# A change to a kernel

A Trainium2 kernel in Tile. Each change is traced through the code before it is run; then its result is given, and at the end why.

## The inputs

From the reference program:

~~~python
D_MODEL = 2048
BATCH = 1
SEQ = 256
DEPTH = 2
N_MIXERS = 4
ROPE_THETA = 500000.0
ROT_FRACTION = 4
NORM_EPS = 1e-6
NEG_INF = -1e30
Q_BLOCK = 128
MOBA_HEADS = D_MODEL // 128
MOBA_HEAD_DIM = 128
MOBA_BLOCK = 256
MOBA_TOPK = 3
MOBA_Q_CHUNK = 32
MLA_HEADS = D_MODEL // 128
MLA_Q_RANK = D_MODEL // 4
MLA_KV_RANK = D_MODEL // 4
MLA_NOPE_DIM = 128
MLA_ROPE_DIM = 64
MLA_V_DIM = 128
SWA_HEADS = D_MODEL // 64
SWA_KV_HEADS = SWA_HEADS // 8
SWA_HEAD_DIM = 64
SWA_WINDOW = 128
DIFF_HEADS = D_MODEL // 256
DIFF_HEAD_DIM = 128
D_FF = ((8 * D_MODEL // 3 + 255) // 256) * 256
CONV_WIDTH = 3
kernel_name = 'hybrid_moba_mla_swa_diff_convffn'
F32 = jnp.float32
~~~

The reference program's inputs, by name, type and shape:

~~~text
x: float32 [1, 256, 2048]
attn_norm: float32 [2, 2048]
ffn_norm: float32 [2, 2048]
moba_wq: float32 [1, 2048, 2048]
moba_wk: float32 [1, 2048, 2048]
moba_wv: float32 [1, 2048, 2048]
moba_gq: float32 [1, 128]
moba_gk: float32 [1, 128]
moba_wo: float32 [1, 2048, 2048]
mla_wq_a: float32 [1, 2048, 512]
mla_g_qa: float32 [1, 512]
mla_wq_b: float32 [1, 512, 3072]
mla_wkv_a: float32 [1, 2048, 576]
mla_g_kva: float32 [1, 512]
mla_wkv_b: float32 [1, 512, 4096]
mla_g_qn: float32 [1, 128]
mla_g_kn: float32 [1, 128]
mla_g_qr: float32 [1, 64]
mla_g_kr: float32 [1, 64]
mla_wo: float32 [1, 2048, 2048]
swa_wq: float32 [0, 2048, 2048]
swa_wk: float32 [0, 2048, 256]
swa_wv: float32 [0, 2048, 256]
swa_gq: float32 [0, 64]
swa_gk: float32 [0, 64]
swa_sinks: float32 [0, 32]
swa_wo: float32 [0, 2048, 2048]
diff_wq: float32 [0, 2048, 2048]
diff_wk: float32 [0, 2048, 2048]
diff_wv: float32 [0, 2048, 2048]
diff_gq: float32 [0, 128]
diff_gk: float32 [0, 128]
diff_lq1: float32 [0, 128]
diff_lk1: float32 [0, 128]
diff_lq2: float32 [0, 128]
diff_lk2: float32 [0, 128]
diff_g_sub: float32 [0, 256]
diff_wo: float32 [0, 2048, 2048]
ffn_w_gate: float32 [2, 2048, 5632]
ffn_w_up: float32 [2, 2048, 5632]
ffn_conv_w: float32 [2, 3, 5632]
ffn_conv_b: float32 [2, 5632]
ffn_w_down: float32 [2, 5632, 2048]
~~~

## The kernel

This version passes the check below. Parts that the changes do not touch are left out, as marked.

~~~python
import math
from contextlib import ExitStack
import numpy as np
import concourse.bass as bass
import concourse.tile as tile
from concourse import mybir
from concourse._compat import with_exitstack
F32 = mybir.dt.float32
F32R = mybir.dt.float32r
BF16 = mybir.dt.bfloat16
AF = mybir.ActivationFunctionType
ALU = mybir.AluOpType
PSUM = bass.MemoryType.PSUM
P = 128
S = 256
D = 2048
NT = S // P
KD = D // P
H = 16
DFF = 5632
NF = DFF // P
EPS = 1e-6
NEG = -1e30
MOBA_SCALE = 128 ** -0.5
MLA_SCALE = 192 ** -0.5
KVN = 288
C_AN, C_FN, C_GQA, C_GKVA, C_GQN, C_GKN, C_CW = 0, 32, 64, 68, 72, 73, 74
C_CB = C_CW + 6 * NF
C_END = C_CB + 2 * NF
T_MC, T_MS, T_LC, T_LS = 0, 64, 128, 256
T_END = 384
G_Q, G_K, G_QR, G_KR = 0, 128, 256, 320
G_END = 384
AHEAD_UNITS = 3
PAIRS = 3
AHEAD_PIECES = 4
WO_OPEN = 8
def halves(o):
    return o.rearrange("p (t s) -> p t s", t=2)
def woven(o):
    return o.rearrange("p t s -> p s t")
def unwoven(o):
    return o.rearrange("p (s t) -> p t s", t=2)
MLA_WEIGHTS = {"k": "mla_wkn", "q": "mla_wqn", "v": "mla_wv", "r": "mla_wqr"}
MLA_ORDER = [
# ... lines 46 to 48 left out
class Stream:
    def __init__(self, nc, raw_pool, part_pool, units, by_two):
        self.by_two = by_two
        self.nc, self.raw_pool, self.part_pool = nc, raw_pool, part_pool
        self.units = units
        self.pieces = [(u, i, n) for u, (_, k, n) in enumerate(units) for i in range(k)]
        self.raw, self.parts = {}, {}
        self.loaded = self.split_to = 0
    def load(self, upto):
        while self.loaded < min(upto, len(self.units)):
            u = self.loaded
            src, k, n = self.units[u]
            t = self.raw_pool.tile([P, 4 * 512], F32, name="raw")
            self.nc.sync.dma_start(t[:, : k * n], src)
            self.raw[u] = t
            self.loaded += 1
    def begin(self, load_x):
        ends = (2, 2, 3, 4, 6, 6, 8, 8, 10, 10, 13, 16)
        load_x(0, 1)
        at = 1
        for u in range(AHEAD_UNITS):
            src, k, n = self.units[u]
            self.raw[u] = t = self.raw_pool.tile([P, 4 * 512], F32, name="raw")
            for i in range(k):
                queue = self.nc.scalar if u == i == 0 else self.nc.sync
                queue.dma_start(t[:, i * n : (i + 1) * n], src[:, i * n : (i + 1) * n])
                end = ends[u * k + i]
                if end > at:
                    load_x(at, end)
                    at = end
        self.loaded = AHEAD_UNITS
    def split(self, upto):
        while self.split_to < min(upto, len(self.pieces)):
            i = self.split_to
            u, j, n = self.pieces[i]
            self.load(u + AHEAD_UNITS)
            k = 2 if i % 2 == 0 and self.by_two(i) else 1
            if i % 2 == 0:
                self.pair = [
                    self.part_pool.tile([P, 2 * 512], F32R, name=name) for name in ("whi", "wlo")
# ... lines 89 to 102 left out
            self.split_to += k
    def take(self, i):
        return self.parts.pop(i)
@with_exitstack
def trunk(ctx: ExitStack, tc: tile.TileContext, a, out):
    nc = tc.nc
    const = ctx.enter_context(tc.tile_pool(name="const", bufs=1))
    keep = ctx.enter_context(tc.tile_pool(name="keep", bufs=1))
    raw_pool = ctx.enter_context(tc.tile_pool(name="raw", bufs=AHEAD_UNITS))
    part_pool = ctx.enter_context(tc.tile_pool(name="parts", bufs=PAIRS))
    small = ctx.enter_context(tc.tile_pool(name="small", bufs=4))
    ps_acc = ctx.enter_context(tc.tile_pool(name="ps_acc", bufs=4, space=PSUM))
    ps_tp = ctx.enter_context(tc.tile_pool(name="ps_tp", bufs=2, space=PSUM))
    ps_sc = ctx.enter_context(tc.tile_pool(name="ps_sc", bufs=2, space=PSUM))
    ctx.enter_context(tc.manual_schedule())
    mm = nc.tensor.matmul
    def units_of(name, n=512):
        w = a[name]
        return [(w[u], w.shape[2] // n, n) for u in range(w.shape[0])]
    def grouped(name, per, g):
        return units_of(name)[g * per : (g + 1) * per]
# ... lines 124 to 132 left out
    for kind, g in MLA_ORDER:
# ... lines 134 to 136 left out
    units += units_of("ffn_down1")
    assert len(units) == 370
    def by_two(i):
        return 24 <= i < 4 * 48 or 4 * 196 <= i < 4 * 222
    ws = Stream(nc, raw_pool, part_pool, units, by_two)
    att = ExitStack()
    att_pool = att.enter_context(tc.tile_pool(name="att", bufs=2))
    xT = keep.tile([P, KD, S], F32, name="xT")
    par = const.tile([P, C_END], F32, name="par")
    ones = const.tile([P, 1], F32, name="ones")
    nc.gpsimd.memset(ones, 1.0)
    zeros = const.tile([P, 512], BF16, name="zeros")
    nc.vector.memset(zeros, 0.0)
    idle = ps_sc.tile([P, 512], F32, name="sc")
    for _ in range(10):
        mm(idle, zeros[:, :P], zeros, start=True, stop=True)
    warm = const.tile([P, 1], F32, name="warm")
    nc.scalar.activation(warm, ones, AF.Square)
    nc.sync.dma_start(par[:, :C_CW], a["par"][:, :C_CW])
    ws.begin(lambda j0, j1: nc.sync.dma_start(xT[:, j0:j1, :], a["xT"][:, j0:j1, :]))
    tab = const.tile([P, T_END], F32, name="tab")
    gains = const.tile([P, G_END], F32, name="gains")
    head_gain = const.tile([P, 2], F32, name="head_gain")
    turned_tab = const.tile([P, 2, 2 * NT, 32], F32, name="turned_tab")
    def load_constants():
        nc.sync.dma_start(par[:, C_CW:], a["par"][:, C_CW:])
        nc.sync.dma_start(tab, a["tab"])
        for off, name in (
            (G_Q, "moba_gq"), (G_K, "moba_gk"), (G_QR, "mla_g_qr"), (G_KR, "mla_g_kr"),
        ):
            src = a[name]
            n = src.shape[1]
            nc.sync.dma_start(
                gains[:, off : off + n],
                bass.AP(tensor=src.tensor, offset=src.offset, ap=[[0, P], [1, n]]),
            )
        for i, name in enumerate(("moba_gq", "moba_gk")):
            src = a[name]
            nc.sync.dma_start(
                head_gain[:, i : i + 1],
                bass.AP(tensor=src.tensor, offset=src.offset, ap=[[1, P], [1, 1]]),
            )
    def gained(dst, c, sn, rot, off):
        g = gains[:, off : off + rot]
        hf = rot // 2
        def over(s):
            return s[:, None, :].to_broadcast([P, NT, s.shape[1]])
        tc_ = tab[:, c : c + NT * rot].rearrange("p (t r) -> p t r", t=NT)
        ts_ = tab[:, sn : sn + NT * rot].rearrange("p (t r) -> p t r", t=NT)
        nc.vector.tensor_tensor(dst[:, :NT], tc_, over(g), op=ALU.mult)
        nc.vector.tensor_tensor(dst[:, NT:, :hf], ts_[:, :, :hf], over(g[:, hf:]), op=ALU.mult)
        nc.vector.tensor_tensor(dst[:, NT:, hf:], ts_[:, :, hf:], over(g[:, :hf]), op=ALU.mult)
    def moba_gains():
        nc.gpsimd.memset(head_gain[:32, :], 1.0)
        for i, off in enumerate((G_Q, G_K)):
            gained(turned_tab[:, i], T_MC, T_MS, 32, off)
    ident = const.tile([P, P], F32, name="ident")
    nc.gpsimd.memset(ident, 0.0)
# ... lines 195 to 198 left out
    mhalf = const.tile([P, 16], F32, name="mhalf")
    nc.gpsimd.memset(mhalf, -0.5)
    mask = const.tile([P, 3 * P], F32, name="mask")
# ... lines 202 to 209 left out
    def at(q, f, *args):
        side.setdefault(q, []).append((f, args))
    def first(q, f, *args):
        ahead.setdefault(q, []).append((f, args))
    def add(f, *args):
        quanta.append((f, args))
        return len(quanta) - 1
    def tok_major(state, lhs, kt, k_last, t_hi, t_lo, n):
        if kt == 0:
            state["acc"] = [ps_acc.tile([P, 512], F32, name="acc") for _ in range(NT)]
        src = lhs()
        def product(t, part):
            w = halves(t_lo if part == 1 else t_hi)[:, :, : n // 2]
            mm(
                state["acc"][t][:, :n], src[:, kt, t, int(part == 2)], woven(w),
                start=kt == 0 and part == 0, stop=kt == k_last and part == 2,
            )
# ... lines 227 to 232 left out
    def open_bank(state):
        state["acc"] = ps_acc.tile([P, 512], F32, name="acc")
    def feat_major(state, rhs, k0, k_last, first, t_hi, t_lo, n, half=0):
        if first and half == 0 and "acc" not in state:
            open_bank(state)
        src = rhs()
        o = state["acc"][:, half * S : (half + 1) * S]
        for k in range(n // P):
            kt = k0 + k
            w_hi, w_lo = t_hi[:, k * P : (k + 1) * P], t_lo[:, k * P : (k + 1) * P]
            hi, lo = (woven(src[:, kt, :, part]) for part in range(2))
            mm(o, w_hi, hi, start=first and k == 0, stop=False, skip_group_check=True)
            mm(o, w_hi, lo, start=False, stop=False, skip_group_check=True)
            mm(o, w_lo, hi, start=False, stop=kt == k_last, skip_group_check=True)
# ... lines 247 to 249 left out
        src = rhs()
# ... lines 251 to 262 left out
    class Norm:
        def __init__(self, gain_col, spread):
            self.gain_col, self.spread = gain_col, spread
            self.h, self.sq, self.kept = None, {}, None
        def high(self, j):
            if self.h is None:
                t = keep.tile([P, KD * 2 * S], F32R, name="h")
                self.h = t.rearrange("p (k t a s) -> p k t a s", k=KD, t=NT, a=2)
            g = par[:, self.gain_col + j : self.gain_col + j + 1]
            nc.scalar.activation(self.h[:, j, :, 0], halves(xT[:, j, :]), AF.Copy, scale=g)
        def low(self, j):
            g = par[:, self.gain_col + j : self.gain_col + j + 1]
            hi, lo = self.h[:, j, :, 0], self.h[:, j, :, 1]
            nc.vector.scalar_tensor_tensor(
                lo, halves(xT[:, j, :]), g, hi.bitcast(F32), op0=ALU.mult, op1=ALU.subtract
            )
        def scaled(self, j):
            self.high(j)
            self.low(j)
        def square(self, j):
            if j == 0:
                self.acc = small.tile([P, S], F32, name="nacc", bufs=1)
                nc.scalar.activation(self.acc, xT[:, j, :], AF.Square)
            else:
                self.sq[j] = small.tile([P, S], F32, name="nsq", bufs=3)
                nc.scalar.activation(self.sq[j], xT[:, j, :], AF.Square)
        def total(self, j):
            if j:
                nc.vector.tensor_tensor(self.acc, self.acc, self.sq.pop(j), op=ALU.add)
        def squares4(self, i):
            t = att_pool.tile([P, 4, S], F32, name=f"sq4{min(i, 1)}", bufs=1)
            nc.scalar.activation(t, xT[:, 4 * i : 4 * i + 4, :], AF.Square)
            if i == 0:
                self.acc4 = t
            self.sq4 = t
        def total4(self, i):
            if i < 4:
                nc.vector.tensor_tensor(self.acc4, self.acc4, self.sq4, op=ALU.add)
                return
            self.acc = small.tile([P, S], F32, name="nacc", bufs=1)
            nc.vector.tensor_reduce(
                out=self.acc, in_=self.acc4.rearrange("p k s -> p s k"), op=ALU.add,
                axis=mybir.AxisListType.X,
            )
        def plan(self, q, j):
            at(q, self.high, j)
            at(q, self.square, j)
            at(q + 1, self.low, j)
            at(q + 1, self.total, j)
        def now(self, j):
            self.high(j)
            self.square(j)
            self.low(j)
            self.total(j)
        def sums(self):
            self.rstd = column_rstd(self.acc, 1.0 / D, self.kept)
        def rows(self):
            self.rstd_b = spread_rows(self.rstd) if self.spread else None
    def column_rstd(acc, inv_n, kept=None):
        st = ps_tp.tile([P, 512], F32, name="tp")
        for t in range(NT):
            mm(st[:, t : t + 1], acc[:, t * P : (t + 1) * P], ones, start=True, stop=True)
        ms = small.tile([P, NT], F32, name="ms")
        nc.vector.tensor_scalar(ms, st[:, :NT], inv_n, EPS, op0=ALU.mult, op1=ALU.add)
        r = small.tile([P, NT], F32, name="rstd")
        nc.gpsimd.tensor_tensor(r, ms, mhalf[:, :NT], op=ALU.pow)
        if kept is not None:
            for f, o in kept:
                nc.vector.tensor_scalar(o, ms, EPS / (f * f), None, op0=ALU.mult)
        return r
    def spread_rows(r):
        pb = ps_tp.tile([P, 512], F32, name="tp")
        for t in range(NT):
            nc.tensor.transpose(
                pb[:, t * P : (t + 1) * P], r[:, t : t + 1].to_broadcast([P, P]), ident
            )
        rb = small.tile([P, S], F32, name="rstd_b", bufs=1)
        nc.scalar.copy(rb, pb[:, :S])
        return rb
    def residual(state, j, half):
        x = halves(xT[:, j, :])
        for i in range(2) if half is None else (half,):
            acc = unwoven(state["acc"][:, i * S : (i + 1) * S])
            nc.vector.tensor_tensor(x, x, acc, op=ALU.add)
    def store(j):
        nc.sync.dma_start(out[:, j, :], xT[:, j, :])
    class Heads:
        def __init__(self, state, n_heads, dh, tabs, scale, gain, factor=1.0, eps=None):
            self.eps = eps
            self.state, self.n, self.dh = state, n_heads, dh
            self.tabs, self.scale, self.gain, self.factor = tabs, scale, gain, factor
        def evac(self):
            n, dh = self.n, self.dh
            if dh == P:
                self.x = att_pool.tile([P, NT, n, dh], F32, name="qk", bufs=2)
# ... lines 358 to 367 left out
        def squares(self):
            self.sq = att_pool.tile([P, NT * self.n, self.dh], F32, name="sq", tag="ro1", bufs=1)
            nc.scalar.activation(self.sq, self.x.rearrange("p t n d -> p (t n) d"), AF.Square)
        def squared(self):
            n = NT * self.n
            self.ms = small.tile([P, 16], F32, name="hms")[:, :n]
            nc.vector.tensor_reduce(
                out=self.ms, in_=self.sq, op=ALU.add, axis=mybir.AxisListType.X
            )
        def sums(self):
# ... lines 378 to 391 left out
            self.r = small.tile([P, 16], F32, name="hr" if self.dh == P else "rr")[:, :n]
            nc.gpsimd.tensor_tensor(self.r, self.ms, mhalf[:, :n], op=ALU.pow)
        def inverse(self):
            n = NT * self.n
            self.inv = small.tile([P, 16], F32, name="hinv", bufs=2)[:, :n]
            nc.vector.reciprocal(self.inv, self.r)
        def over(self, other, i0):
            r = self.r.rearrange("p (t n) -> p t n", t=NT)
            o = other.inv.rearrange("p (t n) -> p t n", t=NT)[:, :, i0 : i0 + self.n]
            nc.vector.tensor_tensor(r, r, o, op=ALU.mult)
        def scaled(self):
            n = NT * self.n
            x = self.x.rearrange("p t n d -> p (t n) d")
            nc.vector.tensor_tensor(
                x, x, self.r[:, :, None].to_broadcast([P, n, self.dh]), op=ALU.mult
            )
        def rotate(self, stage):
# ... lines 409 to 413 left out
            def over(s):
                return s[:, :, None, :].to_broadcast([P, NT, n, s.shape[2]])
            ct, st = tab_[:, :NT], tab_[:, NT:]
            if stage == 0:
                self.rot_parts = [
                    att_pool.tile([P, NT, n, rot], F32, name=name, bufs=1) for name in ("ro1", "ro2")
# ... lines 420 to 431 left out
        def turned(self, pair, i0):
            tp = ps_tp.tile([P, 512], F32, name="tp")
            flat = self.x.rearrange("p t n d -> p t (n d)")
            for i in range(2):
                for t in range(NT):
                    c = (i0 + i) * P
                    nc.tensor.transpose(
                        tp[:, (i * NT + t) * P : (i * NT + t + 1) * P], flat[:, t, c : c + P], ident
                    )
            pair["tp"] = tp
        def turned_out(self, dst, tp, i0):
            o = dst[:, i0 : i0 + 2, :].rearrange("p a s -> p (a s)")
            nc.scalar.activation(o, tp, AF.Copy, scale=self.gain())
    def three(o, w_hi, w_lo, m_hi, m_lo, start, stop):
        mm(o, w_hi, m_hi, start=start, stop=False)
        mm(o, w_hi, m_lo, start=False, stop=False)
        mm(o, w_lo, m_hi, start=False, stop=stop)
    class Head:
        def __init__(self, h, qT, kT, v, i, oT, scale, rope=None, parts=False):
            self.h, self.qT, self.kT, self.v, self.i = h, qT, kT, v, i
            self.oT, self.scale, self.rope, self.parts = oT, scale, rope, parts
        def factor(self):
            heads, i = self.scale
            return heads().r.rearrange("p (t n) -> p t n", t=NT)[:, :, i]
        def scores(self):
            sc = ps_sc.tile([P, 512], F32, name="sc")
            qT, kT, i = self.qT(), self.kT(), self.i
            if self.parts:
                (q0, q1), (k0, k) = qT, kT
                mm(sc[:, :P], q0[:, i], k0[:, i], start=True, stop=True)
                three(sc[:, P : 3 * P], q1[:, 0, i], q1[:, 1, i], k[:, 0, i], k[:, 1, i], True, True)
            else:
                qr0, qr1, kr0, kr = self.rope()
                mm(sc[:, :P], qT[:, i, :P], kT[:, i, :P], start=True, stop=False)
                mm(sc[:, :P], qr0, kr0, start=False, stop=True)
                mm(sc[:, P : 3 * P], qT[:, i, P:], kT[:, i], start=True, stop=False)
                three(sc[:, P : 3 * P], qr1[:, 0], qr1[:, 1], kr[:, 0], kr[:, 1], False, True)
            self.sc = sc
        def biased(self):
            self.s = att_pool.tile([P, 3 * P], F32, name="s", bufs=3)
            self.st = small.tile([P, 8], F32, name="sst")
            for c, n, k in ((0, P, 0), (P, S, 1)):
                nc.vector.tensor_tensor_reduce(
                    out=self.s[:, c : c + n], in0=self.sc[:, c : c + n], in1=mask[:, c : c + n],
                    scale=1.0, scalar=-3e38, op0=ALU.add, op1=ALU.max,
                    accum_out=self.st[:, k : k + 1],
                )
            nc.vector.scalar_tensor_tensor(
                self.st[:, 2:4], self.st[:, 0:2], -1.0, self.factor(), op0=ALU.mult, op1=ALU.mult
            )
        def exps(self):
            for c, n, k in ((0, P, 0), (P, S, 1)):
                nc.scalar.activation(
                    self.s[:, c : c + n], self.s[:, c : c + n], AF.Exp,
                    bias=self.st[:, 2 + k : 3 + k], scale=self.factor()[:, k : k + 1],
                    accum_out=self.st[:, 4 + k : 5 + k],
                )
        def normal(self):
            nc.vector.reciprocal(self.st[:, 6:8], self.st[:, 4:6])
            for c, n, k in ((0, P, 0), (P, S, 1)):
                nc.vector.tensor_scalar(
                    self.s[:, c : c + n], self.s[:, c : c + n], self.st[:, 6 + k : 7 + k], None,
                    op0=ALU.mult,
                )
        def turn(self):
            tp = ps_tp.tile([P, 512], F32, name="tp")
            for c in range(3):
                nc.tensor.transpose(tp[:, c * P : (c + 1) * P], self.s[:, c * P : (c + 1) * P], ident)
            self.tp = tp
        def turned(self):
            if not self.parts:
                self.pT = att_pool.tile([P, 3 * P], F32, name="pT", bufs=2)
                nc.scalar.copy(self.pT, self.tp[:, : 3 * P])
                return
            self.pT = att_pool.tile([P, 2, S], F32R, name="pT", bufs=2)
            self.pT1 = att_pool.tile([P, P], F32, name="pT1", bufs=2)
            hi, lo = self.pT[:, 0], self.pT[:, 1]
            nc.scalar.copy(hi, self.tp[:, :S])
            nc.scalar.copy(self.pT1, self.tp[:, S : 3 * P])
            nc.vector.tensor_tensor(lo, self.tp[:, :S], hi.bitcast(F32), op=ALU.subtract)
        def values(self):
            o = ps_sc.tile([P, 512], F32, name="sc")
            v = self.v()
            vs = slice(self.i * P, (self.i + 1) * P)
            if self.parts:
                v0, v1 = v
                three(o[:, :S], v0[:, 0, vs], v0[:, 1, vs], self.pT[:, 0], self.pT[:, 1], True, False)
                mm(o[:, P:S], v1[:, vs], self.pT1, start=False, stop=True)
            else:
                mm(o[:, :S], v[:, 0, vs], self.pT[:, :S], start=True, stop=False)
                mm(o[:, P:S], v[:, 1, vs], self.pT[:, S:], start=False, stop=True)
            self.o = o
        def parted(self):
            oT = self.oT()
            hi, lo = oT[:, self.h, :, 0], oT[:, self.h, :, 1]
            o = halves(self.o[:, :S])
            nc.scalar.copy(hi, o)
            nc.vector.tensor_tensor(lo, o, hi.bitcast(F32), op=ALU.subtract)
        def plan(self, q, q_values):
            at(q, self.scores)
            at(q + 1, self.biased)
            at(q + 2, self.exps)
            at(q + 3, self.normal)
            at(q + 6, self.turn)
            at(q + 7, self.turned)
            at(q_values, self.values)
            at(q_values + 1, self.parted)
    n1 = Norm(C_AN, False)
    env = {}
    def moba_tiles(g):
        if g == 0:
            env["oT"] = att_pool.tile([P, H, NT, 2, P], F32R, name="oT", bufs=1)
        env["qT", g] = (
            att_pool.tile([P, 4, P], F32, name="q0", bufs=1),
            att_pool.tile([P, 2, 4, P], F32R, name="q1", bufs=1),
        )
        env["kT", g] = (
            att_pool.tile([P, 4, P], F32, name="k0", bufs=1),
            att_pool.tile([P, 2, 4, S], F32R, name="k", bufs=1),
        )
        env["v", g] = (
            att_pool.tile([P, 2, 512], F32R, name="v"), att_pool.tile([P, 512], F32, name="v1"),
        )
    def whole(o, src, gain):
        if gain is None:
            nc.scalar.copy(o, src)
        else:
            nc.scalar.activation(o, src, AF.Copy, scale=gain)
    def low_part(hi, lo, src, gain):
        if gain is None:
            nc.vector.tensor_tensor(lo, src, hi.bitcast(F32), op=ALU.subtract)
        else:
            nc.vector.scalar_tensor_tensor(
                lo, src, gain, hi.bitcast(F32), op0=ALU.mult, op1=ALU.subtract
            )
    def in_parts(hi, lo, src, gain):
        whole(hi, src, gain)
        low_part(hi, lo, src, gain)
    def queries_out(dst, tp, i0, gain):
        q0, q1 = dst
        src = tp.rearrange("p (a t s) -> p a t s", a=2, t=NT)
        hi, lo = q1[:, 0, i0 : i0 + 2], q1[:, 1, i0 : i0 + 2]
        whole(hi, src[:, :, 1], gain)
        whole(q0[:, i0 : i0 + 2], src[:, :, 0], gain)
        low_part(hi, lo, src[:, :, 1], gain)
    def keys_out(dst, tp, i0, gain):
        k0, k = dst
        src = tp.rearrange("p (a s) -> p a s", a=2)
        hi, lo = k[:, 0, i0 : i0 + 2], k[:, 1, i0 : i0 + 2]
        whole(hi, src, gain)
        whole(k0[:, i0 : i0 + 2], src[:, :, :P], gain)
        low_part(hi, lo, src, gain)
    def evac_parts(state, key, scale):
        v0, v1 = env[key]
        hi, lo = halves(v0[:, 0]), halves(v0[:, 1])
        first_, second = (unwoven(state["acc"][t][:, :512]) for t in range(NT))
        r = scale()
        nc.scalar.activation(hi, first_, AF.Copy, scale=r[:, 0:1])
        nc.vector.scalar_tensor_tensor(
            lo, first_, r[:, 0:1], hi.bitcast(F32), op0=ALU.mult, op1=ALU.subtract
        )
        nc.scalar.activation(halves(v1), second, AF.Copy, scale=r[:, 1:2])
    def evac_values(state, key, scale):
        for t in range(NT):
            dst, src = halves(env[key][:, t, :]), unwoven(state["acc"][t][:, :512])
            if scale is None:
                nc.scalar.copy(dst, src)
            else:
                nc.scalar.activation(dst, src, AF.Copy, scale=scale()[:, t : t + 1])
    def plan_turns(q, hs, out):
        for i0 in (0, 2):
            pair = {}
            at(q + i0 // 2, hs.turned, pair, i0)
            at(q + i0 // 2 + 1, lambda p=pair, i0=i0: out(p["tp"], i0))
    at(-1, n1.scaled, 0)
    eps_qk = const.tile([P, 2, NT], F32, name="eps_qk")
    n1.kept = [(MOBA_SCALE, eps_qk[:, 0]), (1.0, eps_qk[:, 1])]
    at(9, load_constants)
    at(17, moba_gains)
    for g in range(4):
        for kind in "qkv":
            state = {"first": g == 0 and kind == "q"}
            for kt in range(KD):
                q = add(tok_major, state, lambda: n1.h, kt, KD - 1)
                if g == 0 and kind == "q" and kt + 1 < KD:
                    first(q + 1, n1.scaled, kt + 1)
            if g == 0 and kind == "q":
                for i in range(4):
                    at(q + 5 + 3 * i, n1.squares4, i)
                for i in range(1, 5):
                    at(q + 7 + 3 * i, n1.total4, i)
                at(q + 21, n1.sums)
            if kind == "q":
                at(q, moba_tiles, g)
            if kind == "v":
                at(q, evac_parts, state, ("v", g), lambda: n1.rstd)
                q_v = q
                continue
            w = "qk".index(kind)
            hs = Heads(
                state, 4, P, lambda w=w: turned_tab[:, w], None,
                lambda w=w: head_gain[:, w : w + 1], 1.0 if w else MOBA_SCALE, eps_qk[:, w],
            )
            env[kind, g] = hs
            at(q, hs.evac)
            at(q + 1, hs.squares)
            if w:
                d = 0 if g else 6
                at(q + 2, hs.squared)
                at(q + d + 2, hs.sums)
                at(q + d + 5, hs.scaled)
                at(q + d + 5, hs.rotate, 0)
                at(q + d + 6, hs.rotate, 1)
                plan_turns(q + d + 9, hs, lambda tp, i0, g=g, hs=hs: keys_out(env["kT", g], tp, i0, hs.gain()))
                q_k = q + d + 11
            else:
                at(q + 2, hs.squared)
                at(q + (23 if g == 0 else 3), hs.sums)
                at(q + 4, hs.rotate, 0)
                at(q + 5, hs.rotate, 1)
                plan_turns(q + 8, hs, lambda tp, i0, g=g, hs=hs: queries_out(env["qT", g], tp, i0, hs.gain()))
        for i in range(4):
            hd = Head(
                4 * g + i, lambda g=g: env["qT", g], lambda g=g: env["kT", g], lambda g=g: env["v", g],
                i, lambda: env["oT"], (lambda g=g: env["q", g], i), parts=True,
            )
            q0 = q_k + 1 + (2 * i if g == 3 else 3 * i)
            hd.plan(q0, max(q0 + 9, q_v + 2 + i))
    def plan_wo(norm, order):
        states = {}
        seen = set()
        done = {}
        ready = []
        last = None
        for j, kq in order:
            wide = j >= WO_OPEN
            pr = j if wide else j // 2 - KD
            states.setdefault(pr, {})
            fresh = pr not in seen
            seen.add(pr)
            def work(t_hi, t_lo, n, j=j, kq=kq, pr=pr, fresh=fresh):
                if fresh:
                    open_bank(states[pr])
                feat_major(states[pr], lambda: env["oT"], 4 * kq, KD - 1, fresh, t_hi, t_lo, n, j % 2)
            def work_wide(t_hi, t_lo, n, kq=kq, pr=pr, fresh=fresh):
                feat_wide(states[pr], lambda: env["oT"], 4 * kq, KD - 1, fresh, t_hi, t_lo, n)
            last = add(work_wide if wide else work)
            done[j] = done.get(j, 0) + 1
            if wide:
                if done[j] == 4:
                    at(last, residual, states[pr], j, None)
                    ready.append((last, j))
            elif done[j] == 4 and done.get(j ^ 1, 0) == 4:
                for jj in (j & ~1, j | 1):
                    at(last, residual, states[pr], jj, jj % 2)
                    ready.append((last, jj))
        nxt = 0.0
        for i, (q, jj) in enumerate(ready):
            nxt = max(nxt, q + 1)
            if i < KD - 1:
                norm.plan(int(nxt), jj)
                nxt += 2.5
            else:
                at(int(nxt) - 1, norm.now, jj)
        at(last + 3, norm.sums)
        at(last + 4, norm.rows)
        return last
# ... lines 699 to 701 left out
    def open_ffn(layer):
        if layer == 0:
            att.close()
        else:
            att2.close()
        ffn["stack"] = ExitStack()
        ffn["pool"] = ffn["stack"].enter_context(tc.tile_pool(name=f"ffn{layer}", bufs=2))
        ffn["a"] = ffn["pool"].tile([P, NF, NT, 2, P], F32R, name="a", bufs=1)
        ffn["g"] = [ffn["pool"].tile([P, S + 2], F32, name=f"g{i}", bufs=1) for i in range(2)]
        for g in ffn["g"]:
            nc.vector.memset(g[:, 0:2], 0.0)
    class FTile:
        def __init__(self, layer, j, norm):
            self.layer, self.j, self.norm = layer, j, norm
            self.gate, self.up = {}, {}
        def cw(self, i):
            c = C_CW + (self.layer * 3 + i) * NF + self.j
            return par[:, c : c + 1]
        def rest(self, state):
            state["lo"] = ffn["pool"].tile([P, S], F32, name="lo")
            nc.scalar.copy(state["lo"], state["acc"][:, S:])
        def total(self, state):
            nc.vector.tensor_tensor(state["lo"], state["lo"], state["acc"][:, :S], op=ALU.add)
            return unwoven(state["lo"])
        def evac_gate(self):
            self.g = ffn["g"][self.j % 2]
            nc.vector.tensor_tensor(
                halves(self.g[:, 2:]), self.total(self.gate), halves(self.norm.rstd_b), op=ALU.mult
            )
        def conv_last(self):
            self.c = ffn["pool"].tile([P, S], F32, name="c")
            cb = C_CB + self.layer * NF + self.j
            nc.scalar.activation(
                self.c, self.g[:, 2:], AF.Identity, bias=par[:, cb : cb + 1], scale=self.cw(2)
            )
        def conv_rest(self):
            for i in (1, 0):
                nc.vector.scalar_tensor_tensor(
                    self.c, self.g[:, i : i + S], self.cw(i), self.c, op0=ALU.mult, op1=ALU.add
                )
        def silu(self):
            nc.scalar.activation(self.c, self.c, AF.Silu)
        def scaled(self):
            nc.vector.tensor_tensor(self.c, self.c, self.norm.rstd_b, op=ALU.mult)
        def product(self):
            c = halves(self.c)
            nc.vector.tensor_tensor(c, c, self.total(self.up), op=ALU.mult)
        def high(self):
            nc.scalar.copy(ffn["a"][:, self.j, :, 0], halves(self.c))
        def low(self):
            hi, lo = ffn["a"][:, self.j, :, 0], ffn["a"][:, self.j, :, 1]
            nc.vector.tensor_tensor(lo, halves(self.c), hi.bitcast(F32), op=ALU.subtract)
    def plan_gate_up(layer, norm):
        for j in range(NF):
            f = FTile(layer, j, norm)
            for kind, st in (("g", f.gate), ("u", f.up)):
                for kq in range(4):
                    q = add(lambda t_hi, t_lo, n, st=st, kq=kq: feat_wide(
                        st, lambda: norm.h, 4 * kq, KD - 1, kq == 0, t_hi, t_lo, n))
                if kind == "g":
                    if j == 0:
                        at(q, open_ffn, layer)
                    at(q, f.rest, st)
                    at(q + 1, f.evac_gate)
                    at(q + 2, f.conv_last)
                    at(q + 3, f.conv_rest)
                    at(q + 4, f.silu)
                    at(q + 4, f.scaled)
                else:
                    at(q, f.rest, st)
                    at(q + 1, f.product)
                    at(q + 2, f.high)
                    at(q + 3, f.low)
# ... lines 775 to 792 left out
    att2 = ExitStack()
    q_start = len(quanta)
    def open_mla():
        nonlocal att_pool
        ffn["stack"].close()
        att_pool = att2.enter_context(tc.tile_pool(name="att2", bufs=2))
        env["ckv"] = att_pool.tile([P, NT, 2 * KVN], F32, name="ckv", tag="ro2", bufs=1)
        env["ckvT"] = att_pool.tile([P, 4, NT, 2, P], F32R, name="ckvT", bufs=1)
        env["cqT"] = att_pool.tile([P, 4, NT, 2, P], F32R, name="cqT", bufs=1)
        env["oT"] = att_pool.tile([P, H, NT, 2, P], F32R, name="oT", bufs=1)
        env["qr0"] = att_pool.tile([P, 8, P], F32, name="qr0", bufs=1)
        env["qr1"] = att_pool.tile([P, 2, 8, P], F32R, name="qr1", bufs=1)
        env["kr0"] = att_pool.tile([P, 2, P], F32, name="kr0", bufs=1)
        env["kr"] = att_pool.tile([P, 2, 2, S], F32R, name="kr", bufs=1)
    def kva_evac(state, half):
        for t in range(NT):
            nc.scalar.activation(
                halves(env["ckv"][:, t, half * KVN : (half + 1) * KVN]),
                unwoven(state["acc"][t][:, :KVN]),
                AF.Copy, scale=n3.rstd[:, t : t + 1],
            )
    def kva_stats():
        ss = small.tile([P, NT, 2], F32, name="kvss")
        for t in range(NT):
            for k, (lo, hi) in enumerate(((0, 512), (512, 576))):
                junk = att_pool.tile([P, 512], F32, name="kvjunk", tag="ro1", bufs=1)
# ... lines 819 to 823 left out
        ms = small.tile([P, NT * 2], F32, name="kvms")
        nc.vector.tensor_scalar(ms, ss.rearrange("p t k -> p (t k)"), EPS, None, op0=ALU.add)
        env["kvr"] = small.tile([P, NT * 2], F32, name="kvr")
        nc.gpsimd.tensor_tensor(env["kvr"], ms, mhalf[:, : NT * 2], op=ALU.pow)
    def kva_scale():
        r = env["kvr"]
        for t in range(NT):
            c = env["ckv"][:, t]
            nc.vector.tensor_scalar(c[:, :512], c[:, :512], r[:, 2 * t : 2 * t + 1], None, op0=ALU.mult)
            nc.vector.scalar_tensor_tensor(
                c[:, 512:], c[:, 512:], r[:, 2 * t + 1 : 2 * t + 2], gains[:, G_KR : G_KR + 64],
                op0=ALU.mult, op1=ALU.mult,
            )
    def kva_rotate():
        env["krr"] = att_pool.tile([P, NT, 2, 64], F32, name="krr", bufs=1)
        for t in range(NT):
# ... lines 840 to 842 left out
            t1 = att_pool.tile([P, 64], F32, name="kro1", bufs=2)
            t2 = att_pool.tile([P, 64], F32, name="kro2", bufs=2)
# ... lines 845 to 849 left out
    def kva_turn(r):
        tp = ps_tp.tile([P, 512], F32, name="tp")
        for t in range(NT):
            nc.tensor.transpose(
                tp[:, t * P : (t + 1) * P], env["ckv"][:, t, r * P : (r + 1) * P], ident
            )
        env["ckv_tp", r] = tp
    def kva_turned(r):
        hi, lo = env["ckvT"][:, r, :, 0], env["ckvT"][:, r, :, 1]
        g = par[:, C_GKVA + r : C_GKVA + r + 1]
        in_parts(hi, lo, halves(env["ckv_tp", r][:, :S]), g)
    def kr_turn():
        tp = env["kr_tp"] = ps_tp.tile([P, 512], F32, name="tp")
        for t in range(NT):
            nc.tensor.transpose(
                tp[:, t * P : (t + 1) * P], env["krr"][:, t].rearrange("p i d -> p (i d)"), ident
            )
    def kr_turned():
        tp = env["kr_tp"]
        for i in range(2):
            rows = slice(i * 64, (i + 1) * 64)
            hi, lo = env["kr"][:, i, 0], env["kr"][:, i, 1]
            nc.vector.tensor_copy(hi[rows], tp[rows, :S])
            nc.vector.tensor_tensor(lo[rows], tp[rows, :S], hi[rows].bitcast(F32), op=ALU.subtract)
            nc.vector.tensor_copy(env["kr0"][rows, i], tp[rows, :P])
    cq = {}
    def cq_part(state, r):
        g = par[:, C_GQA + r : C_GQA + r + 1]
        src = unwoven(state["acc"][:, :S])
        hi, lo = env["cqT"][:, r, :, 0], env["cqT"][:, r, :, 1]
        nc.scalar.activation(hi, src, AF.Copy, scale=g)
        nc.vector.scalar_tensor_tensor(lo, src, g, hi.bitcast(F32), op0=ALU.mult, op1=ALU.subtract)
        if r == 0:
            cq["acc"] = att_pool.tile([P, S], F32, name="cacc", bufs=1)
            nc.scalar.activation(halves(cq["acc"]), src, AF.Square)
        else:
            sq = small.tile([P, S], F32, name="nsq", bufs=3)
            nc.scalar.activation(halves(sq), src, AF.Square)
            nc.vector.tensor_tensor(cq["acc"], cq["acc"], sq, op=ALU.add)
    def cq_sums():
        st = ps_tp.tile([P, 512], F32, name="tp")
        for t in range(NT):
            mm(st[:, t : t + 1], cq["acc"][:, t * P : (t + 1) * P], ones, start=True, stop=True)
        ms = small.tile([P, NT], F32, name="cms")
# ... lines 894 to 898 left out
        f = small.tile([P, NT], F32, name="cf")
        nc.gpsimd.tensor_tensor(f, ms, mhalf[:, :NT], op=ALU.pow)
        cq["scale"] = small.tile([P, NT], F32, name="cscale", bufs=1)
        nc.vector.tensor_tensor(cq["scale"], f, r, op=ALU.mult)
    def gained_tables():
        env["gtab"] = att_pool.tile([P, 2 * NT, 64], F32, name="gtab", bufs=1)
        gained(env["gtab"], T_LC, T_LS, 64, G_QR)
        for i in range(2):
            rest = slice((1 - i) * 64, (2 - i) * 64)
            nc.gpsimd.memset(env["kr0"][:, i], 0.0)
            for t in range(2):
                nc.vector.tensor_copy(env["kr"][rest, i, t], zeros[rest, :S])
# ... lines 911 to 927 left out
    for r in range(4):
        state = {}
        for kq in range(4):
            q = add(lambda t_hi, t_lo, n, st=state, kq=kq: feat_major(
                st, lambda: n3.h, 4 * kq, KD - 1, kq == 0, t_hi, t_lo, n))
        at(q, cq_part, state, r)
    at(q + 4, cq_sums)
    def open_room():
        t = keep.tile([P, KD * 2 * S], F32, name="room", tag="h")
        env["room"] = t[:, : 32 * S].rearrange("p (k s) -> p k s", k=32)
    at(q, open_room)
    def mla_tiles(g):
        i = 4 * (g % 2)
        env["qT", g] = env["room"][:, i : 4 + i]
        env["kT", g] = env["room"][:, 8 + i : 12 + i]
        i = 4 * (g % 3)
        env["v", g] = env["room"][:, 16 + i : 20 + i].rearrange("p (t c) s -> p t (c s)", t=NT)
    def column(c):
        return lambda: par[:, c : c + 1]
    for kind, g in MLA_ORDER:
        state = {}
        for kt in range(4):
            q = add(tok_major, state, lambda kind=kind: env["ckvT" if kind in "kv" else "cqT"], kt, 3)
        if kind == "k":
            at(q, mla_tiles, g)
        if kind == "v":
            at(q, evac_values, state, ("v", g), None)
            continue
        if kind == "r":
            hs = Heads(state, 8, 64, lambda: env["gtab"], lambda: cq["scale"], None, MLA_SCALE)
            env["r", g] = hs
            at(q, hs.evac)
            at(q + 1, hs.squares)
            at(q + 2, hs.squared)
            at(q + 3, hs.rotate, 0)
            at(q + 4, hs.rotate, 1)
            at(q + 2, hs.sums)
            at(q + 6, hs.inverse)
            plan_turns(q + 9, hs, lambda tp, i0, u=g: queries_out(
                (env["qr0"], env["qr1"]), tp, 4 * u + i0, None))
            continue
        hs = Heads(state, 4, P, None, None if kind == "k" else lambda: cq["scale"],
                   column(C_GKN if kind == "k" else C_GQN), 1.0 if kind == "k" else MLA_SCALE)
        at(q, hs.evac)
        at(q + 1, hs.squares)
        at(q + 2, hs.squared)
        at(q + 2, hs.sums)
        if kind == "q":
            at(q + 5, lambda hs=hs, g=g: hs.over(env["r", g // 2], g % 2 * 4))
        at(q + 5, hs.scaled)
        plan_turns(q + 8, hs, lambda tp, i0, g=g, hs=hs, kind=kind: hs.turned_out(env[kind + "T", g], tp, i0))
        if kind == "q":
            for i in range(4):
                h = 4 * g + i
                hd = Head(
                    h, lambda g=g: env["qT", g], lambda g=g: env["kT", g], lambda g=g: env["v", g],
                    i, lambda: env["oT"], (lambda g=g: env["r", g // 2], h % 8),
                    rope=lambda h=h: (
                        env["qr0"][:, h // 2], env["qr1"][:, :, h // 2],
                        env["kr0"][:, h % 2], env["kr"][:, h % 2],
                    ),
                )
                q0 = q + 11 + (2 if g == 3 else 3) * i
                hd.plan(q0, q0 + 9)
    n4 = Norm(C_FN + KD, True)
    plan_wo(n4, WO_ORDER2)
    plan_gate_up(1, n4)
    plan_down_feat(None)
    assert len(quanta) == len(ws.pieces), (len(quanta), len(ws.pieces))
    ws.split(1)
    for f, args in side.pop(-1):
        f(*args)
    for q, (f, args) in enumerate(quanta):
        for g, gargs in ahead.pop(q, []):
            g(*gargs)
        ws.split(q + min(1 + q // 6, AHEAD_PIECES) + (1 + q) % 2 * by_two(q))
        f(*args, *ws.take(q))
        for g, gargs in side.pop(q, []):
            g(*gargs)
# ... lines 1007 to 1010 left out
def wo_order(opened):
    order = []
    for lo, hi in ((0, opened), *((j, j + 2) for j in range(opened, KD, 2))):
        if hi - lo > 2:
            for kqs in ((0, 1), (2,), (3,)):
                order += [(j, kq) for j in range(lo, hi) for kq in kqs]
        else:
            order += [(j, kq) for j in range(lo, hi) for kq in range(4)]
    return order
WO_ORDER = WO_ORDER2 = wo_order(WO_OPEN)
def _units(pieces, per=4):
    n = pieces.shape[0]
    return np.ascontiguousarray(
        pieces.reshape(n // per, per, P, -1).transpose(0, 2, 1, 3).reshape(n // per, P, -1)
    )
def _by_token(w, n=512):
    k, m = w.shape
    return _units(w.reshape(k // P, P, m // n, n).transpose(2, 0, 1, 3).reshape(-1, P, n))
def _feature_pieces(w):
    k, m = w.shape
    return w.reshape(k // 512, 4, P, m // P, P).transpose(3, 0, 2, 1, 4).reshape(m // P, k // 512, P, 512)
def _by_feature(w, order=None):
    p = _feature_pieces(w)
    if order is not None:
        p = np.stack([p[j, kq] for j, kq in order])
    return _units(p.reshape(-1, P, 512))
def _columns(v):
    return v.reshape(-1, P).T
def _rotary(rot):
    half = rot // 2
    inv = np.float32(500000.0) ** (-np.arange(half, dtype=np.float32) / np.float32(half))
    ang = np.arange(S, dtype=np.float32)[:, None] * inv.astype(np.float32)[None, :]
    c, s = np.cos(ang).astype(np.float32), np.sin(ang).astype(np.float32)
    cc = np.concatenate([c, c], 1).reshape(NT, P, rot).transpose(1, 0, 2).reshape(P, NT * rot)
    ss = np.concatenate([-s, s], 1).reshape(NT, P, rot).transpose(1, 0, 2).reshape(P, NT * rot)
    return cc, ss
# ... lines 1047 to 1077 left out
def kernel(**inputs):
# ... lines 1079 to 1082 left out
    for name, v in _layout(inputs).items():
        v = np.ascontiguousarray(v)
        arrays[f"in_{name}"] = v
        aps[name] = nc.dram_tensor(
            f"in_{name}", v.shape, mybir.dt.from_np(v.dtype), kind="ExternalInput"
        ).ap()
    out = nc.dram_tensor("out_0", (P, KD, S), F32, kind="ExternalOutput").ap()
# ... lines 1090 to 1094 left out
~~~

## The check

Each version is built for the chip and then run in the instruction-level simulator with its race detector on. The run must end, and the outputs must be finite and agree with the reference within bounds. A version can fail by a data race, a semaphore race, a deadlock, NaN or inf, wrong values, a read of memory that it has not written, or a refusal by the build. The simulator fills memory that was never written with NaN and refuses most reads of bytes that still belong to an earlier tile. Tile gives a tile its slot at its first write; tiles of one tag take their slots in the order in which the code first writes them, while other ready work may be reordered; a deadlock over slots is found when the kernel is built.

## Change 1, to the kernel above

~~~diff
--- before.py
+++ after.py
@@ -34,6 +34,7 @@
 AHEAD_UNITS = 3
 PAIRS = 3
 AHEAD_PIECES = 4
+BY_PIECE = 5
 WO_OPEN = 8
 def halves(o):
     return o.rearrange("p (t s) -> p t s", t=2)
@@ -59,7 +60,9 @@
             u = self.loaded
             src, k, n = self.units[u]
             t = self.raw_pool.tile([P, 4 * 512], F32, name="raw")
-            self.nc.sync.dma_start(t[:, : k * n], src)
+            step = n if u < BY_PIECE else k * n
+            for c in range(0, k * n, step):
+                self.nc.sync.dma_start(t[:, c : c + step], src[:, c : c + step])
             self.raw[u] = t
             self.loaded += 1
     def begin(self, load_x):
@@ -158,24 +161,27 @@
     gains = const.tile([P, G_END], F32, name="gains")
     head_gain = const.tile([P, 2], F32, name="head_gain")
     turned_tab = const.tile([P, 2, 2 * NT, 32], F32, name="turned_tab")
-    def load_constants():
-        nc.sync.dma_start(par[:, C_CW:], a["par"][:, C_CW:])
-        nc.sync.dma_start(tab, a["tab"])
-        for off, name in (
-            (G_Q, "moba_gq"), (G_K, "moba_gk"), (G_QR, "mla_g_qr"), (G_KR, "mla_g_kr"),
-        ):
-            src = a[name]
-            n = src.shape[1]
-            nc.sync.dma_start(
-                gains[:, off : off + n],
-                bass.AP(tensor=src.tensor, offset=src.offset, ap=[[0, P], [1, n]]),
-            )
-        for i, name in enumerate(("moba_gq", "moba_gk")):
+    def load_gain(name, off):
+        src = a[name]
+        n = src.shape[1]
+        nc.sync.dma_start(
+            gains[:, off : off + n],
+            bass.AP(tensor=src.tensor, offset=src.offset, ap=[[0, P], [1, n]]),
+        )
+    def load_moba():
+        nc.sync.dma_start(tab[:, :T_LC], a["tab"][:, :T_LC])
+        for i, (name, off) in enumerate((("moba_gq", G_Q), ("moba_gk", G_K))):
+            load_gain(name, off)
             src = a[name]
             nc.sync.dma_start(
                 head_gain[:, i : i + 1],
                 bass.AP(tensor=src.tensor, offset=src.offset, ap=[[1, P], [1, 1]]),
             )
+    def load_rest():
+        nc.sync.dma_start(par[:, C_CW:], a["par"][:, C_CW:])
+        nc.sync.dma_start(tab[:, T_LC:], a["tab"][:, T_LC:])
+        load_gain("mla_g_qr", G_QR)
+        load_gain("mla_g_kr", G_KR)
     def gained(dst, c, sn, rot, off):
         g = gains[:, off : off + rot]
         hf = rot // 2
@@ -442,6 +448,16 @@
         def turned_out(self, dst, tp, i0):
             o = dst[:, i0 : i0 + 2, :].rearrange("p a s -> p (a s)")
             nc.scalar.activation(o, tp, AF.Copy, scale=self.gain())
+    class Slots:
+        def __init__(self):
+            self.used = []
+        def take(self, q):
+            while True:
+                u = sorted(self.used + [q])
+                if len(set(u)) == len(u) and all(c - a >= 3 for a, c in zip(u, u[2:])):
+                    self.used = u
+                    return q
+                q += 1
     def three(o, w_hi, w_lo, m_hi, m_lo, start, stop):
         mm(o, w_hi, m_hi, start=start, stop=False)
         mm(o, w_hi, m_lo, start=False, stop=False)
@@ -527,6 +543,19 @@
             o = halves(self.o[:, :S])
             nc.scalar.copy(hi, o)
             nc.vector.tensor_tensor(lo, o, hi.bitcast(F32), op=ALU.subtract)
+        def plan_by(self, q, tp, sc):
+            q = sc.take(q)
+            at(q, self.scores)
+            at(q + 1, self.biased)
+            at(q + 2, self.exps)
+            at(q + 3, self.normal)
+            q_turn = tp.take(q + 6)
+            at(q_turn, self.turn)
+            at(q_turn + 1, self.turned)
+            q_values = sc.take(q_turn + 3)
+            at(q_values, self.values)
+            at(q_values + 1, self.parted)
+            return q
         def plan(self, q, q_values):
             at(q, self.scores)
             at(q + 1, self.biased)
@@ -598,16 +627,21 @@
                 nc.scalar.copy(dst, src)
             else:
                 nc.scalar.activation(dst, src, AF.Copy, scale=scale()[:, t : t + 1])
-    def plan_turns(q, hs, out):
+    def plan_turns(q, hs, out, slots=None):
         for i0 in (0, 2):
             pair = {}
-            at(q + i0 // 2, hs.turned, pair, i0)
-            at(q + i0 // 2 + 1, lambda p=pair, i0=i0: out(p["tp"], i0))
+            if slots is not None:
+                q = slots.take(q)
+            at(q, hs.turned, pair, i0)
+            at(q + 1, lambda p=pair, i0=i0: out(p["tp"], i0))
+            q += 1
+        return q
     at(-1, n1.scaled, 0)
     eps_qk = const.tile([P, 2, NT], F32, name="eps_qk")
     n1.kept = [(MOBA_SCALE, eps_qk[:, 0]), (1.0, eps_qk[:, 1])]
-    at(9, load_constants)
-    at(17, moba_gains)
+    at(12, load_moba)
+    at(44, load_rest)
+    at(20, moba_gains)
     for g in range(4):
         for kind in "qkv":
             state = {"first": g == 0 and kind == "q"}
@@ -620,7 +654,7 @@
                     at(q + 5 + 3 * i, n1.squares4, i)
                 for i in range(1, 5):
                     at(q + 7 + 3 * i, n1.total4, i)
-                at(q + 21, n1.sums)
+                at(q + 25, n1.sums)
             if kind == "q":
                 at(q, moba_tiles, g)
             if kind == "v":
@@ -636,7 +670,7 @@
             at(q, hs.evac)
             at(q + 1, hs.squares)
             if w:
-                d = 0 if g else 6
+                d = 0 if g else 9
                 at(q + 2, hs.squared)
                 at(q + d + 2, hs.sums)
                 at(q + d + 5, hs.scaled)
@@ -646,10 +680,11 @@
                 q_k = q + d + 11
             else:
                 at(q + 2, hs.squared)
-                at(q + (23 if g == 0 else 3), hs.sums)
-                at(q + 4, hs.rotate, 0)
-                at(q + 5, hs.rotate, 1)
-                plan_turns(q + 8, hs, lambda tp, i0, g=g, hs=hs: queries_out(env["qT", g], tp, i0, hs.gain()))
+                at(q + (27 if g == 0 else 3), hs.sums)
+                d = 0 if g else 2
+                at(q + d + 4, hs.rotate, 0)
+                at(q + d + 5, hs.rotate, 1)
+                plan_turns(q + d + 8, hs, lambda tp, i0, g=g, hs=hs: queries_out(env["qT", g], tp, i0, hs.gain()))
         for i in range(4):
             hd = Head(
                 4 * g + i, lambda g=g: env["qT", g], lambda g=g: env["kT", g], lambda g=g: env["v", g],
@@ -944,6 +979,7 @@
         env["v", g] = env["room"][:, 16 + i : 20 + i].rearrange("p (t c) s -> p t (c s)", t=NT)
     def column(c):
         return lambda: par[:, c : c + 1]
+    slots_tp, slots_sc = Slots(), Slots()
     for kind, g in MLA_ORDER:
         state = {}
         for kt in range(4):
@@ -964,7 +1000,7 @@
             at(q + 2, hs.sums)
             at(q + 6, hs.inverse)
             plan_turns(q + 9, hs, lambda tp, i0, u=g: queries_out(
-                (env["qr0"], env["qr1"]), tp, 4 * u + i0, None))
+                (env["qr0"], env["qr1"]), tp, 4 * u + i0, None), slots_tp)
             continue
         hs = Heads(state, 4, P, None, None if kind == "k" else lambda: cq["scale"],
                    column(C_GKN if kind == "k" else C_GQN), 1.0 if kind == "k" else MLA_SCALE)
@@ -975,7 +1011,10 @@
         if kind == "q":
             at(q + 5, lambda hs=hs, g=g: hs.over(env["r", g // 2], g % 2 * 4))
         at(q + 5, hs.scaled)
-        plan_turns(q + 8, hs, lambda tp, i0, g=g, hs=hs, kind=kind: hs.turned_out(env[kind + "T", g], tp, i0))
+        q_out = plan_turns(
+            q + 8, hs, lambda tp, i0, g=g, hs=hs, kind=kind: hs.turned_out(env[kind + "T", g], tp, i0),
+            slots_tp,
+        )
         if kind == "q":
             for i in range(4):
                 h = 4 * g + i
@@ -987,8 +1026,7 @@
                         env["kr0"][:, h % 2], env["kr"][:, h % 2],
                     ),
                 )
-                q0 = q + 11 + (2 if g == 3 else 3) * i
-                hd.plan(q0, q0 + 9)
+                q_out = hd.plan_by(q_out + 1, slots_tp, slots_sc) + 1
     n4 = Norm(C_FN + KD, True)
     plan_wo(n4, WO_ORDER2)
     plan_gate_up(1, n4)
~~~

### Trace

1. The hunks in order.
- `BY_PIECE = 5` and `load`: units 3 and 4 reach their "raw" tile in four column DMAs.
- `load_constants` becomes `load_moba` and `load_rest`. This touches `tab`, `gains`, `head_gain` and `par`.
- `Slots`: a planner with distinct quanta and at most two takes in any three consecutive quanta.
- `plan_by`: head planning through `Slots`, for the "tp" and "sc" PSUM tags.
- `plan_turns`: optional slots, and it returns the next quantum.
- MoBA timing: loads at 12 and 44, gains at 20, `n1.sums` at q+25, later sums and rotations for g=0.
- MLA: turns and heads go through `slots_tp` and `slots_sc`, which moves reads of "qk", "s", "pT" and room, and the writes of oT.

2. Loads. `begin` covers units 0 to 2. For u=3 and 4, `step = n` = 512 and c = 0, 512, 1024, 1536, so the four slices cover the same 2048 columns. Every byte `split` can use has been issued; closed by `range(0, k * n, step)`.

3. Constants. Does any reader come before its load?
- `moba_gains` at 20 uses `tab` columns 0:64 and 64:128, plus G_Q and G_K. All are loaded at 12.
- `par[:, C_CW:]` serves the FFN, after quantum 44. C_GKN=73 lies in the first load.
- T_LC onward, G_QR and G_KR serve MLA.
- Closed by `at(12, load_moba)` and `at(44, load_rest)`.

4. MoBA g=0. The q projection ends at q=15. `d = 0 if g else 2` gives d=2 here, so rotate is at 21 and 22, after the gains at 20. q turns are at 25 and 26. `n1.sums` is at 40. Both `hs.sums` are at 42 (15+27 and 31+9+2), after `eps_qk`. `evac_parts` at 47 uses `n1.rstd` from 40. K scaling and rotation are at 45 and 46, turns at 49 and 50, heads at 52, 55, 58, 61. The new q0 and k tiles of g=1 are first written at 72 and later, after the last scores at 61. "qk" has two slots; x of q lives 15–26, x of k 31–50, and the next is at 63. No fault here.

5. MLA planning. `MLA_ORDER` is partly left out (lines 46 to 48), so exact quanta are not printed. What is printed: 14 projections (k, q, v for four groups, r for two) of four quanta each, and r and k of a group must be planned before its q for its heads to read them. One compatible order is r0 k0 q0 v0 k1 q1 v1 r1 k2 q2 v2 k3 q3 v3, with quanta counted from the first, so a projection m ends at 4m+3.

6. First trips of `slots_tp`. r0 takes 12, 13; k0 takes 15, 16; q0 takes 19, 20 and returns 21. Heads go through `plan_by(q_out + 1, ...)+ 1`: scores 22, 24, 26, 28; turns 28, 30, 32, 34; values 31, 33, 35, 37. These four turns are reserved before k1 is planned. Nothing fits between two takes that are two apart with neighbours: 28, 29, 30 spans 2, and `c - a >= 3` refuses it.

7. Middle trips. k1 (q=19) asks 27 and gets it, then asks 28; 28 to 34 are refused, and 35 is accepted (32, 34, 35). q1 (q=23) asks 31 and gets 37, then 38. Its heads score at 40, 42, 44, 46 and turn at 46, 48, 50, 52; values fall at 49, 51, 53, 55. r1 gets 40, 41; k2 (q=35) gets 43, 44. q2 (q=39) asks 47 and is pushed past every reserved turn to 53, then 55. The planner therefore moved q2's second turn from the former 48 to 55.

8. Does anything bound how long q2's x may wait? Yes: `self.x = att_pool.tile([P, NT, n, dh], F32, name="qk", bufs=2)` in `evac`, reached for each k and q projection since dh is 128. `evac` is still at the fixed quantum `at(q, hs.evac)`; only its last reader, `hs.turned`, moved. In order: k2's x lives 35–44, q2's 39–55, k3's from 47 until its turns (56 and 58). q3's evac at 51 is a third "qk" tile while q2's and k3's are both still to be read by transposes written later.

9. Could that wait simply be served later? The pool runs under `tc.manual_schedule()`, so the order of the code stands. q3's evac at 51 must wait for q2's transposes at 53 and 55. Quantum 55 on TensorE also holds head 7's `values`, registered earlier; it needs `turned` at 53, whose `nc.scalar.copy` for `pT` lies after the evac. The engine of `evac` is in a left-out part. If it is ScalarE, the copy is behind it in a strict-FIFO queue, as the Trainium skill's PSUM page says, and the ring closes. If it is VectorE, head 5's `parted` at 52 stalls likewise, and it holds the "sc" bank that head 7's `values` at 55 needs.

10. Does another order avoid it? With q2 at m=8, k2 at m=7, r1 at m=6: q1's heads still reserve turns 46 to 52, so q2's turns land at 53 and 55 again, and q3 follows at 47 or 51. k2's evac at 31 then also precedes k1's turn at 35, while q1's x is live until 38. The blocking follows from two-apart turns, not from one order, though an unseen order might spread them.

11. Other places. "s" (three slots): each turn precedes the fourth biased, for example turn 28 before biased 29. "pT": two live at most. Room: q2's qT is rewritten at 54, long after g0's scores at 28.

12. The consumer of oT. The output projection starts at 56; by `wo_order` its kq=2 pieces start at 72 and kq=3 at 80. q2's heads score at 57 to 63, with values at 66, 68, 70, 72, so head 11 is parted at 73. q3's turns land at 59 and 61; its heads score at 64, 75, 77, 79, with values at 73, 84, 86, 88. `feat_major` at 80 would read heads 13 to 15 of `env["oT"]` before any write; the former last parted was at 78. That is a second fault, an unwritten read.

13. Ranking. The slot cycle on "qk" comes at the build, before any run; the oT read would appear only in a run. Both rest on an order compatible with the printed constraints, not on the printed order. The forecast is a deadlock over the two "qk" slots, with an unwritten oT read as the next possibility.

Verdict before the run: it deadlocks (chance of passing: 14 in 100).

### Result

The version deadlocked.

~~~text
DeadlockException: Deadlock detected!
Tile qk_12217 (needed by I-12218, InstActivation from kernel.py::373) is waiting for a slot of tag 'qk' (without tag= or offset=, a tile's tag is its name) of pool 'att2' (bufs=2); all of that tag's slots are held by qk_11958, qk_12133.
Tile raw_12315 (needed by I-12316, InstDMACopy from kernel.py::65) is waiting for a slot of tag 'raw' (without tag= or offset=, a tile's tag is its name) of pool 'raw' (bufs=3); all of that tag's slots are held by raw_12040, raw_12136, raw_12220.
If the tiles on a line above must be live at the same time, raise bufs= for their tag or give some of them another tag.
  line 1128, in kernel: with tile.TileContext(nc) as tc:
~~~

## Trying a fix

Steps 7 to 9 found this fault. Tile qk_12217, first written by I-12218 at line 373, finds both "qk" slots of pool att2 held by qk_11958 and qk_12133. Raw_12315, needed by I-12316, is stuck on the "raw" tag. A repair must keep projection turns at their former quanta.

~~~diff
--- before.py
+++ after.py
@@ -451,12 +451,11 @@
     class Slots:
         def __init__(self):
-            self.used = []
-        def take(self, q):
-            while True:
-                u = sorted(self.used + [q])
-                if len(set(u)) == len(u) and all(c - a >= 3 for a, c in zip(u, u[2:])):
-                    self.used = u
-                    return q
-                q += 1
+            self.used, self.heads = [], [0, 0, 0]
+        def take(self, q, last):
+            def crowd(c):
+                return self.used.count(c), sum(abs(u - c) < 2 for u in self.used)
+            q = min(range(min(q, last), last + 1), key=crowd)
+            self.used.append(q)
+            return q
     def three(o, w_hi, w_lo, m_hi, m_lo, start, stop):
         mm(o, w_hi, m_hi, start=start, stop=False)
@@ -544,17 +543,18 @@
             nc.scalar.copy(hi, o)
             nc.vector.tensor_tensor(lo, o, hi.bitcast(F32), op=ALU.subtract)
-        def plan_by(self, q, tp, sc):
-            q = sc.take(q)
+        def plan_by(self, q, last, tp, sc):
+            q = sc.take(max(q, tp.heads[-3] - 1), last)
             at(q, self.scores)
             at(q + 1, self.biased)
             at(q + 2, self.exps)
             at(q + 3, self.normal)
-            q_turn = tp.take(q + 6)
+            q_turn = tp.take(max(q + 6, tp.heads[-1], sc.heads[-2] - 1), last + 6)
             at(q_turn, self.turn)
             at(q_turn + 1, self.turned)
-            q_values = sc.take(q_turn + 3)
+            q_values = sc.take(max(q_turn + 3, sc.heads[-1]), last + 9)
             at(q_values, self.values)
             at(q_values + 1, self.parted)
-            return q
+            tp.heads.append(q_turn)
+            sc.heads.append(q_values)
         def plan(self, q, q_values):
             at(q, self.scores)
@@ -628,9 +628,7 @@
             else:
                 nc.scalar.activation(dst, src, AF.Copy, scale=scale()[:, t : t + 1])
-    def plan_turns(q, hs, out, slots=None):
+    def plan_turns(q, hs, out):
         for i0 in (0, 2):
             pair = {}
-            if slots is not None:
-                q = slots.take(q)
             at(q, hs.turned, pair, i0)
             at(q + 1, lambda p=pair, i0=i0: out(p["tp"], i0))
@@ -981,4 +979,8 @@
         return lambda: par[:, c : c + 1]
     slots_tp, slots_sc = Slots(), Slots()
+    for m, (kind, g) in enumerate(MLA_ORDER):
+        if kind != "v":
+            q = len(quanta) + 4 * m + 3 + (9 if kind == "r" else 8)
+            slots_tp.used += [q, q + 1]
     for kind, g in MLA_ORDER:
         state = {}
@@ -1001,5 +1003,5 @@
             at(q + 6, hs.inverse)
             plan_turns(q + 9, hs, lambda tp, i0, u=g: queries_out(
-                (env["qr0"], env["qr1"]), tp, 4 * u + i0, None), slots_tp)
+                (env["qr0"], env["qr1"]), tp, 4 * u + i0, None))
             continue
         hs = Heads(state, 4, P, None, None if kind == "k" else lambda: cq["scale"],
@@ -1014,5 +1016,4 @@
         q_out = plan_turns(
             q + 8, hs, lambda tp, i0, g=g, hs=hs, kind=kind: hs.turned_out(env[kind + "T", g], tp, i0),
-            slots_tp,
         )
         if kind == "q":
@@ -1027,5 +1028,6 @@
                     ),
                 )
-                q_out = hd.plan_by(q_out + 1, slots_tp, slots_sc) + 1
+                last = q_out + 1 + (2 if g == 3 else 3) * i
+                hd.plan_by(q_out + 1 + 2 * i, last, slots_tp, slots_sc)
     n4 = Norm(C_FN + KD, True)
     plan_wo(n4, WO_ORDER2)
~~~

Projection turns return to q+8 and q+9, or q+9 and q+10 for "r", so "qk" tiles are released as in the passing version. Head stages may move earlier but never past their former quanta, which also closes step 12's unwritten read of oT. Floors keep the three "s" and two "pT" slots in order. Risks are doubled "tp" or "sc" quanta under the unprinted order, and a fault elsewhere in the change that the build stop hid. No SBUF is added. Chance of passing: 82 in 100.

The patched version passed the check.

The run confirms that the check passes; the patched version was not run on a chip. The patch cures the fault. Given up are the strict `c - a >= 3` and distinct quanta, now preferences, and any slack for the last group's heads. "A repair must keep projection turns at their former quanta" is too strong: in step 5's order, q2's turns need only precede q3's evac at 51. No run tested the floors alone.

## Why change 1 failed

The deciding rule is in the code and the message: a tile needs a slot of its tag before the later work that would free one. `evac` comes at the fixed `at(q, hs.evac)`, while the change let `slots_tp.take` postpone the turns that release the slot. Before the change, turns at q+8 and q+9 protected the same `bufs=2`: in step 5's order q2's tile was free after 48, before 51.

On a chip. The build stops while the instructions are being ordered, so no program exists and nothing reaches a chip.

The trace in hindsight. Steps 7 and 8 decided it: q2's turns pushed to 53 and 55 while `evac` stays fixed on two slots. The recount of the planner gives the same takes.

The quanta in steps 5 to 12 rest on an assumed `MLA_ORDER`, as stated. Step 9 left the engine of `evac` open; the message settles it with InstActivation.

The second fault, oT read too early, was never seen in a run, since the build stopped first. In the assumed order the recount agrees: heads 13 to 15 are parted at 85, 87 and 89, against the read at 80. Head 11, parted at 73, would also miss the read at 72. The patched version cannot be later there than the kernel before the change: its windows end at the former quanta, so heads 11 and 15 are parted by 69 and 78.

To carry over. When a planner may postpone the last read of a tile while its first write stays at a fixed step, place the reservations by hand and check that, in the order of the code, the last read of the tag's oldest tile comes before the write numbered bufs+1, counting that tile's own as the first. Where it comes after, look for a ring as in step 9: work that the last read needs, queued behind the waiting write.
